# A change to a kernel

A Trainium2 kernel in Tile. Each change is traced through the code before it is run; then its result is given, and at the end why.

## The inputs

From the reference program:

~~~python
D_MODEL = 1024
BATCH = 1
SEQ = 256
DEPTH = 2
DEC_BATCH = 8
DEC_SEQ = 16
PAST_LEN = 128
CHUNK = 64
Q_BLOCK = 128
N_EVEN = (DEPTH + 1) // 2
N_ODD = DEPTH // 2
EPS = 1e-6
NEG = -1e30
D_FF = 2816
A_HEADS = 8
A_HEAD_DIM = 64
A_PAST_CHUNKS = 8
A_BAND = (A_PAST_CHUNKS + 1) * CHUNK
A_REL_CLIP = 64
B_HEADS = 4
B_HEAD_DIM = 64
T5_BUCKETS = 32
T5_MAX_DIST = 128
C_HEADS = 16
C_NOPE = 64
C_ROPE = 32
C_V = 64
C_Q_LORA = 384
C_KV_LORA = 256
ROPE_THETA = 10000.0
A_W = A_HEADS * A_HEAD_DIM
B_W = B_HEADS * 2 * B_HEAD_DIM
E_IN_W = 3 * A_W + 3 * B_W
E_OUT_W = A_W + B_W
C_IN_W = C_Q_LORA + C_KV_LORA + C_ROPE
kernel_name = 'chunked_relbias_diffattn_mla_macaron_stream_step'
F32 = jnp.float32
~~~

The reference program's inputs, by name, type and shape:

~~~text
x_prompt: float32 [1, 256, 1024]
x_sample: float32 [8, 16, 1024]
cache_a_k: float32 [1, 8, 128, 8, 64]
cache_a_v: float32 [1, 8, 128, 8, 64]
cache_b_k: float32 [1, 8, 128, 4, 128]
cache_b_v: float32 [1, 8, 128, 4, 128]
cache_c_kv: float32 [1, 8, 128, 256]
cache_c_kr: float32 [1, 8, 128, 32]
t5_bias: float32 [32, 4]
ffn1_norm: float32 [2, 1024]
ffn1_w_gu: float32 [2, 1024, 5632]
ffn1_w_down: float32 [2, 2816, 1024]
mix_norm: float32 [2, 1024]
ffn2_norm: float32 [2, 1024]
ffn2_w_gu: float32 [2, 1024, 5632]
ffn2_w_down: float32 [2, 2816, 1024]
e_w_in: float32 [1, 1024, 3072]
a_rel_bias: float32 [1, 8, 129]
b_lambda_q1: float32 [1, 64]
b_lambda_k1: float32 [1, 64]
b_lambda_q2: float32 [1, 64]
b_lambda_k2: float32 [1, 64]
b_subln: float32 [1, 128]
e_w_out: float32 [1, 1024, 1024]
c_w_in: float32 [1, 1024, 672]
c_q_norm: float32 [1, 384]
c_kv_norm: float32 [1, 256]
c_w_q_up: float32 [1, 384, 1536]
c_w_kv_up: float32 [1, 256, 2048]
c_w_out: float32 [1, 1024, 1024]
final_norm: float32 [1024]
~~~

## The kernel

This version passes the check below. Parts that the changes do not touch are left out, as marked.

~~~python
import math
from contextlib import ExitStack
from itertools import islice
import numpy as np
import concourse.bass as bass
import concourse.tile as tile
from concourse import mybir
from concourse._compat import with_exitstack
F32 = mybir.dt.float32
F32R = mybir.dt.float32r
I32 = mybir.dt.int32
AF = mybir.ActivationFunctionType
ALU = mybir.AluOpType
AX = mybir.AxisListType
PSUM = bass.MemoryType.PSUM
P = 128
D = 1024
KT = D // P
NP = 256
NS = 128
NB = 8
NT = 16
N = NP + NS
FF = 2816
FT = FF // P
PAST = 128
NK = PAST + NT
EPS = 1e-6
NEG = -1e30
BIG = 3.0e38
C_SCALE = 96.0 ** -0.5
LAM_INIT = 0.8 - 0.6 * math.exp(0.0)
CH = 1024
G_FFN1, G_MIX, G_FFN2, G_FIN, G_CQ, G_CKV, G_SUB = 0, 16, 32, 48, 56, 59, 61
G_N = 62
C_ID, C_COMB, C_BM, C_M0, C_TE, C_TO = 0, 128, 192, 200, 202, 586
C_N = 970
def weave(*parts):
    live = [[0, n, g] for n, g in parts]
    while live:
        it = min(live, key=lambda p: p[0] / p[1])
        it[0] += 1
        if next(it[2], live) is live:
            live.remove(it)
def staged(n, *stages):
    kept = [None] * n
    for step in range(n + len(stages) - 1):
        for s in range(len(stages) - 1, -1, -1):
            i = step - s
            if 0 <= i < n:
                kept[i] = stages[s](i, kept[i])
        yield
@with_exitstack
def trunk(ctx, tc, I, O):
    nc = tc.nc
    pool = lambda name, bufs=1, **kw: ctx.enter_context(tc.tile_pool(name=name, bufs=bufs, **kw))
# ... lines 57 to 59 left out
    wspl = pool("wspl", 3)
    nrm = pool("nrm")
    tmp = pool("tmp", 2)
    ps_a = pool("ps_a", 3, space=PSUM)
    ps_s = pool("ps_s", 2, space=PSUM)
    ps_t = pool("ps_t", 1, space=PSUM)
    ps_l = pool("ps_l", 2, space=PSUM)
    def acc_tile():
        return ps_a.tile([P, 512], F32, name="acc")
    ring = [(ps_a, "acc"), (ps_s, "S"), (ps_a, "acc"), (ps_l, "L"), (ps_a, "acc"), (ps_s, "S"), (ps_l, "L")]
    at = [0]
    def ring_tile():
        p, n = ring[at[0] % len(ring)]
        at[0] += 1
        return p.tile([P, 512], F32, name=n)
    def mm(out, l, r, start, stop):
        nc.tensor.matmul(out, lhsT=l, rhs=r, start=start, stop=stop)
    def mm3(out, w, x, start, stop):
        mm(out, w[0], x[0], start, False)
        mm(out, w[0], x[1], False, False)
        mm(out, w[1], x[0], False, stop)
    def split(src, h, l, eng=None):
        nc.scalar.copy(out=h, in_=src)
        (eng or nc.vector).tensor_tensor(out=l, in0=src, in1=h.bitcast(F32), op=ALU.subtract)
    def load_w(src, n=CH, parts=1, eng=None):
        raw = wraw.tile([P, CH], F32, name="raw")
        h = wspl.tile([P, CH], F32R, name="wh")
        l = wspl.tile([P, CH], F32R, name="wl")
        for i in range(parts):
            sl = slice(i * n // parts, (i + 1) * n // parts)
            nc.sync.dma_start(out=raw[:, sl], in_=src[:, sl])
            split(raw[:, sl], h[:, sl], l[:, sl], eng)
        return h, l
    def blk(w, i, n=P):
        return w[0][:, i * n:(i + 1) * n], w[1][:, i * n:(i + 1) * n]
    x = []
    gains = cons.tile([P, G_N], F32, name="gains")
    nc.sync.dma_start(out=gains, in_=I["gains"])
    first_w = []
    gu_first = I["gu0"][0:4].rearrange("c p (k n) -> p k c n", k=KT)
    for j in range(KT // 2):
        raw = wraw.tile([P, CH], F32, name="raw")
        h = wspl.tile([P, CH], F32R, name="wh")
        l = wspl.tile([P, CH], F32R, name="wl")
        for i in range(2):
            d = 2 * j + i
            sl = slice(i * 512, i * 512 + 512)
            nc.sync.dma_start(out=raw[:, sl].rearrange("p (c n) -> p c n", c=4), in_=gu_first[:, d])
            xd = resid.tile([P, N], F32, name=f"x{d}")
            nc.sync.dma_start(out=xd, in_=I["xT"][:, d])
            x.append(xd)
            if j == 0:
# ... lines 112 to 115 left out
    con = cons.tile([P, C_N], F32, name="con")
    ident = con[:, C_ID:C_ID + P]
    comb = con[:, C_COMB:C_COMB + 64]
    bmask = con[:, C_BM:C_BM + NB]
    rope_e = con[:, C_TE:C_TE + N]
    rope_o = con[:, C_TO:C_TO + N]
    ones = cons.tile([P, P], F32, name="ones")
    nc.gpsimd.memset(ones, 1.0)
    gcol = lambda i: gains[:, i:i + 1]
    wu = ring_tile()
    for _ in range(14):
        mm(wu[:, :P], ones, ones, True, True)
    def rsqrt(out, ms, shape):
        r, n = shape
        t = tmp.tile([P, N], F32, name="rs_t", bufs=1)[:r, :n]
        nc.scalar.sqrt(t, ms)
        nc.vector.reciprocal(out, t)
        nc.vector.tensor_tensor(out=t, in0=ms, in1=out, op=ALU.mult)
        nc.vector.tensor_tensor(out=t, in0=t, in1=out, op=ALU.mult)
        nc.vector.tensor_scalar(t, t, -0.5, 1.5, op0=ALU.mult, op1=ALU.add)
        nc.vector.tensor_tensor(out=out, in0=out, in1=t, op=ALU.mult)
    def rsqrt_cols(ms, n):
        out = nrm.tile([P, 16], F32, name="rc_o", bufs=2)[:, :n]
        t = tmp.tile([P, 16], F32, name="rc_t")[:, :n]
        nc.vector.tensor_scalar(t.bitcast(I32), ms.bitcast(I32), 1, None, op0=ALU.logical_shift_right)
        nc.vector.tensor_scalar(out.bitcast(I32), t.bitcast(I32), -1.0, float(0x5F3759DF), op0=ALU.mult, op1=ALU.add)
        for _ in range(3):
            nc.vector.tensor_tensor(out=t, in0=out, in1=out, op=ALU.mult)
            nc.vector.scalar_tensor_tensor(t, t, -0.5, ms, op0=ALU.mult, op1=ALU.mult)
            nc.vector.scalar_tensor_tensor(out, t, 1.5, out, op0=ALU.add, op1=ALU.mult)
        return out
    def spread(rc, c):
        ps = acc_tile()
        for i in range(N // P):
            dg = tmp.tile([P, P], F32, name="dg", bufs=3)
            nc.vector.tensor_scalar(dg, ident, rc[:, c + i:c + i + 1], None, op0=ALU.mult)
            mm(ps[:, i * P:(i + 1) * P], ones, dg, True, True)
        return ps
    class Stats:
        def __init__(self):
            self.acc = nrm.tile([P, N], F32, name="ssq", bufs=2)
            self.first = True
        def add(self, src, onpool=False):
            if onpool:
                sq = self.acc if self.first else tmp.tile([P, N], F32, name="sq")
                nc.gpsimd.tensor_tensor(out=sq, in0=src, in1=src, op=ALU.mult)
                if not self.first:
                    nc.gpsimd.tensor_tensor(out=self.acc, in0=self.acc, in1=sq, op=ALU.add)
            elif self.first:
                nc.scalar.activation(self.acc, src, AF.Square)
            else:
                sq = tmp.tile([P, N], F32, name="sq")
                nc.scalar.activation(sq, src, AF.Square)
                nc.gpsimd.tensor_tensor(out=self.acc, in0=self.acc, in1=sq, op=ALU.add)
            self.first = False
        def rstd(self, count):
            ps = ps_t.tile([P, 512], F32, name="T")
            mm(ps[:, :N], ones, self.acc, True, True)
            ms = tmp.tile([P, N], F32, name="ms", bufs=1)
            nc.vector.tensor_scalar(ms, ps[:, :N], 1.0 / count, EPS, op0=ALU.mult, op1=ALU.add)
            out = nrm.tile([P, N], F32, name="rstd")
            rsqrt(out, ms, (P, N))
            return out
        def sums(self, pc, c, src=None, start=True, stop=True):
            src = self.acc if src is None else src
            for i in range(N // P):
                mm(pc[:, c + i:c + i + 1], src[:, i * P:(i + 1) * P], ones[:, 0:1], start and (stop or i == 0),
                   stop and (start or i == 2))
    def rstd_cols(pc, *counts):
        n = 3 * len(counts)
        ms = tmp.tile([P, 16], F32, name="rc_m")[:, :n]
        for j, c in enumerate(counts):
            nc.vector.tensor_scalar(ms[:, 3 * j:3 * j + 3], pc[:, 3 * j:3 * j + 3], 1.0 / c, EPS, op0=ALU.mult, op1=ALU.add)
        return rsqrt_cols(ms, n)
    class Sub:
        def __init__(self, g):
            self.stats = Stats()
            self.h = [None] * KT
            self.l = [None] * KT
            self.g = g
        def push(self, d, onpool=False):
            if self.g is None:
                if d < KT - 1:
                    self.stats.add(x[d])
                return
            h = nrm.tile([P, N], F32R, name=f"xh{d}", tag=f"xh{d}")
            l = nrm.tile([P, N], F32R, name=f"xl{d}", tag=f"xl{d}")
            g = gcol(self.g + d)
            nc.scalar.activation(h, x[d], AF.Copy, scale=g)
            nc.vector.scalar_tensor_tensor(l, x[d], g, h.bitcast(F32), op0=ALU.mult, op1=ALU.subtract)
            self.h[d], self.l[d] = h, l
            self.stats.add(x[d], onpool)
        def k(self, d, sl=slice(0, N)):
            return self.h[d][:, sl], self.l[d][:, sl]
    def proj(sub, w, m=P, new=acc_tile):
        ps = new()
        for k in range(KT):
            mm3(ps[:m, :N], blk(w, k, m), sub.k(k), k == 0, k == KT - 1)
        return ps
    def together(sub, blocks, new=ring_tile):
        out = [new() for _ in blocks(0)]
        for k in range(KT):
            for ps, w in zip(out, blocks(k)):
                mm3(ps[:, :N], w, sub.k(k), k == 0, k == KT - 1)
        return out
    def pair(sub, w0, w1, new=ring_tile):
        return together(sub, lambda k: (blk(w0, k), blk(w1, k)), new)
    def add_resid(ps, d, coef):
        nc.vector.scalar_tensor_tensor(x[d], ps[:, :N], coef, x[d], op0=ALU.mult, op1=ALU.add)
    def ffn(sub, gu, down, g_next, pre=()):
        with tc.tile_pool(name="ffn", bufs=1) as fp, tc.tile_pool(name="ffnt", bufs=2) as ft:
            gt = []
            held = []
            rstd = None
            if pre:
                g0, u0, g1, u1 = together(sub, lambda k: [blk(pre[k // 2], 4 * (k % 2) + c) for c in range(4)])
                held = [(0, g0, u0), (1, g1, u1)]
                rstd = sub.stats.rstd(D)
            for f in range(len(held), FT):
                wg = load_w(gu[2 * f])
                if f == 0:
                    held.append((0, *pair(sub, wg, load_w(gu[1]))))
                    continue
                pg = proj(sub, wg, new=ring_tile)
                if rstd is None:
                    rstd = sub.stats.rstd(D)
                pu = proj(sub, load_w(gu[2 * f + 1]), new=ring_tile)
                held.append((f, pg, pu))
                for f_, pg, pu in held:
                    g = ft.tile([P, N], F32, name="g")
                    s = ft.tile([P, N], F32, name="s")
                    u = ft.tile([P, N], F32, name="u")
                    nc.vector.tensor_tensor(out=g, in0=pg[:, :N], in1=rstd, op=ALU.mult)
                    nc.scalar.activation(s, g, AF.Silu)
                    nc.vector.tensor_tensor(out=u, in0=pu[:, :N], in1=rstd, op=ALU.mult)
                    nc.vector.tensor_tensor(out=u, in0=u, in1=s, op=ALU.mult)
                    h = fp.tile([P, N], F32R, name=f"gh{f_}")
                    l = fp.tile([P, N], F32R, name=f"gl{f_}")
                    split(u, h, l)
                    gt.append((h, l))
                held = []
            nxt = Sub(g_next)
            for d in range(KT):
                ps = ring_tile()
                for c0 in range(0, FT, 8):
                    n = min(8, FT - c0)
                    w = load_w(down[d][:, c0 * P:(c0 + n) * P], n * P)
                    for j in range(n):
                        k = c0 + j
                        mm3(ps[:, :N], blk(w, j), gt[k], k == 0, k == FT - 1)
                add_resid(ps, d, 0.5)
                nxt.push(d)
            return nxt
    def soft_prompt(ap, S, bias, c, bufs=2):
        s = ap.tile([P, N], F32, name="sS")
        e = ap.tile([P, N], F32, name="e", bufs=bufs)
        nm = ap.tile([P, 2], F32, name="nm", bufs=4)
        sm = ap.tile([P, 2], F32, name="sm", bufs=4)
        for j, sl, bsl in ((0, slice(0, 128), slice(128, 256)), (1, slice(128, 384), slice(0, 256))):
            nc.vector.tensor_tensor_reduce(out=s[:, sl], in0=S[:, sl], in1=bias[:, bsl], scale=-c, scalar=BIG,
                                           op0=ALU.add, op1=ALU.min, accum_out=nm[:, j:j + 1])
            nc.scalar.activation(e[:, sl], s[:, sl], AF.Exp, bias=nm[:, j:j + 1], scale=-1.0,
                                 accum_out=sm[:, j:j + 1])
        nc.vector.reciprocal(sm, sm)
        return e, sm
    def normed(ap, e, rs):
        for j, sl in ((0, slice(0, 128)), (1, slice(128, 384))):
            nc.vector.tensor_scalar(e[:, sl], e[:, sl], rs[:, j:j + 1], None, op0=ALU.mult)
        return e
    def pair_out(po, v, i, wTs, ot):
        cols = [v[:, :, (2 * i + r) * 64:(2 * i + r) * 64 + 64] for r in range(2)]
        av_prompt(*[(po[64 * r:64 * r + 64], cols[r][:, 0], cols[r][:, 1], wTs[r]) for r in range(2)])
        split_to(po[:, :256], ot[i][0][:, :256], ot[i][1][:, :256])
    def scores_prompt(*heads):
        S = [ps_s.tile([P, 512], F32, name="S") for _ in heads]
        for s, (q, k) in zip(S, heads):
            mm(s[:, 0:128], q[:, 0:128], k[:, 0:128], True, True)
        for s, (q, k) in zip(S, heads):
            mm(s[:, 128:384], q[:, 128:256], k[:, 0:256], True, True)
        return S
    def transpose_prompt(ap, w, bufs=2):
        pt = ps_t.tile([P, 512], F32, name="T")
        for j in range(3):
            nc.tensor.transpose(pt[:, j * P:(j + 1) * P], w[:, j * P:(j + 1) * P], ident)
        wT = ap.tile([P, N], F32, name="wT", bufs=bufs)
        nc.scalar.copy(out=wT, in_=pt[:, :N])
        return wT
    def av_prompt(*heads):
        for out, v0, v1, wT in heads:
            mm(out[:, 0:256], v0, wT[:, 0:256], True, False)
        for out, v0, v1, wT in heads:
            mm(out[:, 128:256], v1, wT[:, 256:384], False, True)
    def split_to(src, h, l):
        nc.scalar.copy(out=h, in_=src)
        nc.vector.tensor_tensor(out=l, in0=src, in1=h.bitcast(F32), op=ALU.subtract)
    def out_half(ot, w_dram, half, finish, new=acc_tile, eng=None):
        for dp in range(KT // 2):
            w = load_w(w_dram[half, dp], eng=eng)
            for j in range(2):
                d = 2 * dp + j
                ps = new()
                for k in range(4):
                    mm3(ps[:, :N], blk(w, 4 * j + k), ot[4 * half + k], k == 0, k == 3)
                add_resid(ps, d, 1.0)
                if finish is not None:
                    finish.push(d)
                yield
    def even_mixer(sub, g_next):
        with ExitStack() as es:
            mp = es.enter_context(tc.tile_pool(name="mix", bufs=1))
            ap = es.enter_context(tc.tile_pool(name="att", bufs=2))
            ot = [(mp.tile([P, N], F32R, name=f"oh{i}", tag=f"oh{i}"),
                   mp.tile([P, N], F32R, name=f"ol{i}", tag=f"ol{i}")) for i in range(8)]
            bt = {}
            for nm, nh in (("b", 4), ("a", 8)):
                t = mp.tile([P, nh, NP], F32, name="bt_" + nm)
                nc.sync.dma_start(out=t, in_=I["bias_" + nm])
                nc.gpsimd.memset(t[0:64, :, 192:256], NEG)
                sb = mp.tile([P, NK], F32, name="sb_" + nm)
                nc.sync.dma_start(out=sb, in_=I["sbias_" + nm])
                bt[nm] = (t, sb)
            lv = mp.tile([P, 4, 64], F32, name="lv")
            LV = I["lamv"]
            nc.sync.dma_start(out=lv, in_=bass.AP(LV.tensor, LV.offset, [[0, P], [64, 4], [1, 64]]))
            lt = mp.tile([P, 64], F32, name="lt")
            le = mp.tile([P, 2], F32, name="le")
            for j in range(2):
                nc.vector.tensor_tensor(out=lt, in0=lv[:, 2 * j], in1=lv[:, 2 * j + 1], op=ALU.mult)
                nc.vector.tensor_reduce(out=le[:, j:j + 1], in_=lt, axis=AX.X, op=ALU.add)
            nc.scalar.activation(le, le, AF.Exp)
            nlam = mp.tile([P, 1], F32, name="nlam")
            nc.vector.tensor_tensor(out=nlam, in0=le[:, 1:2], in1=le[:, 0:1], op=ALU.subtract)
            nc.vector.tensor_scalar(nlam, nlam, -LAM_INIT, None, op0=ALU.add)
            sgn = mp.tile([P, 1], F32, name="sgn")
            nc.vector.scalar_tensor_tensor(sgn, con[:, C_M0 + 1:C_M0 + 2], nlam, con[:, C_M0:C_M0 + 1],
                                           op0=ALU.mult, op1=ALU.add)
            g08 = mp.tile([P, 1], F32, name="g08")
            nc.vector.tensor_scalar(g08, gcol(G_SUB), 1.0 - LAM_INIT, None, op0=ALU.mult)
            st = {}
            qkv = {}
            for nm in "ba":
                qbd = mp.tile([P, 4, NB, 32], F32, name="qbd_" + nm)
                nc.gpsimd.memset(qbd, 0.0)
                qkv[nm] = [mp.tile([P, 4, N], F32, name="q_" + nm), mp.tile([P, 4, N], F32, name="k_" + nm),
                           mp.tile([P, 3, 512], F32, name="v_" + nm), qbd]
            def project(nm, base, new=acc_tile, eng=None):
                q, k, v, qbd = qkv[nm]
                two = []
                for i in range(4):
                    if "rstd" not in st and i == 0:
                        two = pair(sub, *[load_w(I["e_in"][base + j]) for j in range(2)], new)
                    ps = two.pop(0) if two else proj(sub, load_w(I["e_in"][base + i], eng=eng), new=new)
                    if "rstd" not in st:
                        pc = acc_tile()
                        sub.stats.sums(pc, 0)
                        st["nat"] = rstd_cols(pc, D)
                        st["rstd"] = nrm.tile([P, N], F32, name="rstd")
                        nc.scalar.copy(out=st["rstd"], in_=spread(st["nat"], 0)[:, :N])
                    nc.vector.scalar_tensor_tensor(q[:, i], ps[:, :N], 0.125, st["rstd"], op0=ALU.mult, op1=ALU.mult)
                    for r in range(2):
                        nc.gpsimd.tensor_copy(out=qbd[r * 64:r * 64 + 64, i, :, r * NT:(r + 1) * NT],
                                              in_=q[r * 64:r * 64 + 64, i, NP:].rearrange("p (b t) -> p b t", b=NB))
                    yield
                for i in range(4):
                    ps = proj(sub, load_w(I["e_in"][base + 4 + i], eng=eng), new=new)
                    nc.vector.tensor_tensor(out=k[:, i], in0=ps[:, :N], in1=st["rstd"], op=ALU.mult)
                    yield
# ... lines 383 to 398 left out
            def sample(nm, nout):
                q, k, v, qbd = qkv[nm]
                sb = bt[nm][1]
                pn = ap.tile([P, NB, NT], F32, name="pn", bufs=1)
                if nm == "a":
                    po = [ps_l.tile([P, 512], F32, name="L"), ps_l.tile([P, 512], F32, name="L")]
                    pos = lambda i: po[i // 2][:, (i % 2) * 256:(i % 2) * 256 + 256]
                    w = 32
                else:
                    po = [ps_l.tile([P, 512], F32, name="L")]
# ... lines 409 to 414 left out
                def weights(b, _):
                    kb = ap.tile([P, 4, NK], F32, name="kb")
                    nc.sync.dma_start(out=kb[:, :, 0:PAST], in_=I["ck_" + nm][b].rearrange("p (i k) -> p i k", i=4))
                    nc.gpsimd.tensor_copy(out=kb[:, :, PAST:], in_=k[:, :, NP + b * NT:NP + (b + 1) * NT])
                    S = ps_s.tile([P, 512], F32, name="S")
                    for i in range(4):
                        mm(S[32 * i:32 * i + 32, :NK], qbd[:, i, b], kb[:, i], True, True)
                    s = ap.tile([P, NK], F32, name="ss")
                    e = ap.tile([P, NK], F32, name="se", bufs=3)
                    nmx = ap.tile([P, 1], F32, name="snm")
                    sm = ap.tile([P, 1], F32, name="ssm")
# ... lines 426 to 434 left out
                def turn(b, e):
                    vb = ap.tile([P, 512], F32, name="vb")
                    nc.sync.dma_start(out=vb, in_=I["cv_" + nm][b])
                    T = ps_t.tile([P, 512], F32, name="T")
                    pT = ap.tile([P, P], F32, name="pT")
                    if nm == "a":
                        nc.tensor.transpose(T[:, :P], e[:, :PAST], ident)
                    else:
                        mm(T[:, :n], e[:, :PAST], comb, True, True)
                    nc.scalar.copy(out=pT[:, :n], in_=T[:, :n])
                    return vb, pT
                def values(b, vp):
                    vb, pT = vp
                    for i in range(4):
                        mm(pos(i)[:, b * w:(b + 1) * w], vb[:, i * P:(i + 1) * P], pT[:, i * w:(i + 1) * w],
                           b == 0 and i in first, False)
                yield from staged(NB, weights, lambda b, e: e, turn, values)
                T = ps_t.tile([P, 512], F32, name="T")
                mm(T[:, :n], pn.rearrange("p b t -> p (b t)"), rc, True, True)
                pnT = ap.tile([P, P], F32, name="pnT", bufs=1)
                nc.scalar.copy(out=pnT[:, :n], in_=T[:, :n])
                for i in range(4):
                    bd = ap.tile([P, NB, 32], F32, name="bd")
# ... lines 458 to 465 left out
            bo = mp.tile([P, 4, N], F32, name="bo")
            def b_prompt():
                q, k, v, _ = qkv["b"]
                def weights(h, _):
                    S = scores_prompt(*[(q[r, h], k[r, h]) for r in (slice(0, 64), slice(64, 128))])
                    (e0, r0), (e1, r1) = [soft_prompt(ap, s, bt["b"][0][:, h], 1.0, 4) for s in S]
                    nc.vector.tensor_scalar(r1, r1, nlam, None, op0=ALU.mult)
                    for j, sl in ((0, slice(0, 128)), (1, slice(128, 384))):
                        nc.vector.tensor_scalar(e1[:, sl], e1[:, sl], r1[:, j:j + 1], None, op0=ALU.mult)
                        nc.vector.scalar_tensor_tensor(e0[:, sl], e0[:, sl], r0[:, j:j + 1], e1[:, sl],
                                                       op0=ALU.mult, op1=ALU.add)
                    return e0
                def values(h, wT):
                    po = acc_tile()
                    av_prompt((po, v[:, 0, h * P:(h + 1) * P], v[:, 1, h * P:(h + 1) * P], wT))
                    nc.scalar.copy(out=bo[:, h, 0:256], in_=po[:, :256])
                yield from staged(4, weights, lambda h, e: transpose_prompt(ap, e, 3), values)
            def b_norm():
                pc = acc_tile()
                for h in range(4):
                    sq = tmp.tile([P, N], F32, name="sq")
# ... lines 487 to 491 left out
                for h in range(4):
                    rb = tmp.tile([P, N], F32, name="rb", tag="sq")
# ... lines 494 to 496 left out
            def a_prompt():
                q, k, v, _ = qkv["a"]
                S = {}
                def weights(h, _):
                    i = h // 2
                    if h % 2 == 0:
                        S[h], S[h + 1] = scores_prompt(*[(q[r, i], k[r, i]) for r in (slice(0, 64), slice(64, 128))])
                    return normed(ap, *soft_prompt(ap, S[h], bt["a"][0][:, h], 1.0, 4))
                wTs = {}
                def turn(h, e):
                    wTs[h] = transpose_prompt(ap, e, 3)
                def values(h, _):
                    if h % 2:
                        pair_out(acc_tile(), v, h // 2, [wTs[h - 1], wTs[h]], ot)
                yield from staged(8, weights, lambda h, e: e, turn, values)
            def a_out(i, po):
                p3 = po.rearrange("p (b w) -> p b w", b=NB)
                for r in range(2):
                    rr = slice(64 * r, 64 * r + 64)
                    o3 = [t[rr, 256:].rearrange("p (b t) -> p b t", b=NB) for t in ot[i]]
                    split_to(p3[rr, :, r * NT:(r + 1) * NT], o3[0], o3[1])
            def b_all():
                yield from sample("b", lambda i, po: nc.scalar.copy(out=bo[:, i, 256:], in_=po))
# ... lines 520 to 527 left out
    def mla_mixer(sub, g_next):
        with ExitStack() as es:
            mp = es.enter_context(tc.tile_pool(name="mla", bufs=1))
            ap = es.enter_context(tc.tile_pool(name="matt", bufs=2))
            bmsk = mp.tile([P, NP], F32, name="cmask")
            nc.gpsimd.memset(bmsk, 0.0)
            nc.gpsimd.memset(bmsk[0:64, 192:256], NEG)
            wkT = mp.tile([P, 8, 256], F32, name="wkT", tag="pall")
            nc.sync.dma_start(out=wkT, in_=I["wkT"])
            wv = mp.tile([P, 2, 2, 512], F32, name="wv")
            nc.sync.dma_start(out=wv, in_=I["wv"])
            kr4s = mp.tile([P, NB, NK], F32, name="kr4s")
# ... lines 540 to 544 left out
            slot = lambda shape, dt, name, tag: mp.tile(shape, dt, name=name, tag=tag)
# ... lines 546 to 560 left out
            ckv = mp.tile([P, 2, N], F32, name="ckv")
# ... lines 562 to 571 left out
            kr4 = mp.tile([P, N], F32, name="kr4")
# ... lines 573 to 595 left out
            qq = [[nrm.tile([P, N], F32, name=f"q{t}{i}", tag=f"x{t}{i}") for i in range(KT)] for t in "hl"]
            qrs = mp.tile([P, 2, NB, 8, NT], F32, name="qrs")
# ... lines 598 to 607 left out
            ke = mp.tile([P, 8, NP], F32, name="ke")
            ko = mp.tile([P, 8, NP], F32, name="ko")
# ... lines 610 to 621 left out
            vv = mp.tile([P, 2, 1024], F32, name="vv")
            for hf in range(2):
                wh = wspl.tile([P, CH], F32R, name="wh")
                wl = wspl.tile([P, CH], F32R, name="wl")
                split(wv[:, hf].rearrange("p a b -> p (a b)"), wh, wl)
                for t in range(2):
                    ps = acc_tile()
                    for ct in range(2):
                        cs = ckl(ct, slice(t * P, (t + 1) * P))
                        wb = blk((wh, wl), ct, 512)
                        mm(ps, cs[0], wb[0], ct == 0, False)
                        mm(ps, cs[0], wb[1], False, False)
                        mm(ps, cs[1], wb[0], False, ct == 1)
                    nc.scalar.copy(out=vv[:, t, hf * 512:(hf + 1) * 512], in_=ps)
            ot = [(mp.tile([P, N], F32R, name=f"oh{i}", tag=f"oh{i}"),
                   mp.tile([P, N], F32R, name=f"ol{i}", tag=f"ol{i}")) for i in range(8)]
            qa = mp.tile([P, 2, 2, NB, 8, NT], F32, name="qa")
            for r in range(2):
                rr = slice(64 * r, 64 * r + 64)
                for ct in range(2):
                    for g in range(2):
                        ps = acc_tile()
                        for j in range(4):
                            i = 4 * g + j
                            mm(ps[:, j * P:(j + 1) * P], wkT[rr, i, ct * P:(ct + 1) * P], qq[r][i][rr, NP:], True, True)
                        for j in range(4):
                            nc.scalar.copy(out=qa[:, r, ct, :, 4 * g + j],
                                           in_=ps[:, j * P:(j + 1) * P].rearrange("p (b t) -> p b t", b=NB))
            pn = mp.tile([P, 2, NB, NT], F32, name="pn")
            pall = mp.tile([P, NB, 2 * P], F32, name="pall")
            ckn = mp.tile([P, 256], F32, name="ckn")
            T = ps_t.tile([P, 512], F32, name="T")
            for ct in range(2):
                nc.tensor.transpose(T[:, ct * P:(ct + 1) * P], ckv[:, ct, NP:], ident)
            nc.scalar.copy(out=ckn, in_=T[:, :256])
            def scores():
                def weights(b, _):
                    cb = ap.tile([P, 2, NK], F32, name="cb")
                    nc.sync.dma_start(out=cb[:, :, :PAST], in_=I["cckvT"][b].rearrange("p (i k) -> p i k", i=2))
                    nc.gpsimd.tensor_copy(out=cb[:, :, PAST:], in_=ckv[:, :, NP + b * NT:NP + (b + 1) * NT])
                    S = acc_tile()
                    for r in range(2):
                        so = S[:, r * NK:(r + 1) * NK]
                        for ct in range(2):
                            mm(so, qa[:, r, ct, b].rearrange("p i t -> p (i t)"), cb[:, ct], ct == 0, False)
                        mm(so, qrs[:, r, b].rearrange("p i t -> p (i t)"), kr4s[:, b], False, True)
                    mx = ap.tile([P, 2], F32, name="mx")
                    sm = ap.tile([P, 2], F32, name="smx")
                    e = ap.tile([P, 2, NK], F32, name="se")
# ... lines 671 to 673 left out
                    for r in range(2):
                        nc.scalar.activation(e[:, r], S[:, r * NK:(r + 1) * NK], AF.Exp, bias=mx[:, r:r + 1],
                                             scale=C_SCALE, accum_out=sm[:, r:r + 1])
                    nc.vector.reciprocal(sm, sm)
                    for r in range(2):
                        nc.vector.tensor_scalar(pn[:, r, b], e[:, r, PAST:], sm[:, r:r + 1], None, op0=ALU.mult)
                        nc.vector.tensor_scalar(e[:, r, :PAST], e[:, r, :PAST], sm[:, r:r + 1], None, op0=ALU.mult)
                    return e
                def turn(b, e):
                    T = ps_t.tile([P, 512], F32, name="T")
                    for r in range(2):
                        nc.tensor.transpose(T[:, r * P:(r + 1) * P], e[:, r, :PAST], ident)
                    nc.scalar.copy(out=pall[:, b], in_=T[:, :256])
                yield from staged(NB, weights, turn)
            def values():
                T = ps_t.tile([P, 512], F32, name="T")
                for r in range(2):
                    nc.tensor.transpose(T[:, r * P:(r + 1) * P], pn[:, r].rearrange("p b t -> p (b t)"), ident)
                pnT = mp.tile([P, 256], F32, name="pnT", tag="kr4")
                nc.scalar.copy(out=pnT, in_=T[:, :256])
                ac = mp.tile([P, 2, 2, 8, NB, NT], F32, name="ac", tag="qa")
                yield
                for b in range(NB):
                    cn = ap.tile([P, 256], F32, name="cn", tag="cb")
                    nc.sync.dma_start(out=cn, in_=I["cckv"][b])
                    bd = ap.tile([P, 256], F32, name="bd")
                    nc.vector.tensor_scalar(bd, pnT, bmask[:, b:b + 1], None, op0=ALU.mult)
                    ps = acc_tile()
                    for ct in range(2):
                        so = ps[:, ct * 256:(ct + 1) * 256]
                        mm(so, cn[:, ct * P:(ct + 1) * P], pall[:, b], True, False)
                        mm(so, ckn[:, ct * P:(ct + 1) * P], bd, False, True)
                    nc.scalar.copy(out=ac[:, :, :, :, b].rearrange("p c r i t -> p (c r i) t"),
                                   in_=ps.rearrange("p (s t) -> p s t", t=NT))
                    yield
                for g in range(2):
                    ps = acc_tile()
                    for j in range(4):
                        i = 4 * g + j
                        for ct in range(2):
                            for r in range(2):
                                h = 2 * i + r
                                mm(ps[64 * r:64 * r + 64, j * P:(j + 1) * P],
                                   wv[:, h // 8, ct, (h % 8) * 64:(h % 8) * 64 + 64],
                                   ac[:, ct, r, i].rearrange("p b t -> p (b t)"), ct == 0, ct == 1)
# ... lines 719 to 722 left out
            def prompt():
                def weights(h, _):
                    i, r = h // 2, h % 2
                    S, = scores_prompt((qq[r][i], kk[r][:, i]))
                    return normed(ap, *soft_prompt(ap, S, bmsk, C_SCALE, 3))
                wTs = {}
                def turn(h, e):
                    wTs[h] = transpose_prompt(ap, e, 3)
                def values(h, _):
                    if h % 2:
                        pair_out(ps_l.tile([P, 512], F32, name="L"), vv, h // 2, [wTs[h - 1], wTs[h]], ot)
                yield from staged(16, weights, lambda h, e: e, turn, values)
            def sample():
                yield from scores()
                yield from values()
            nxt = Sub(g_next)
            weave((20, sample()), (19, prompt()))
            weave((8, out_half(ot, I["c_out"], 0, None, ring_tile)))
            weave((8, out_half(ot, I["c_out"], 1, nxt, ring_tile)))
            return nxt
    sub = Sub(G_FFN1)
    for d in range(KT):
        sub.push(d)
    nc.sync.dma_start(out=con, in_=I["con"])
    sub = ffn(sub, I["gu0"], I["dn0"], G_MIX, first_w)
    sub = even_mixer(sub, G_FFN2)
    sub = ffn(sub, I["gu1"], I["dn1"], G_FFN1 + 8)
    sub = ffn(sub, I["gu2"], I["dn2"], G_MIX + 8)
    sub = mla_mixer(sub, G_FFN2 + 8)
    sub = ffn(sub, I["gu3"], I["dn3"], None)
    sq = tmp.tile([P, N], F32, name="sq")
    nc.scalar.sqrt(sq[:, 0:1], ones[:, 0:1])
    nc.scalar.activation(sq, x[KT - 1], AF.Square)
    pc = acc_tile()
    sub.stats.sums(pc, 0, stop=False)
    sub.stats.sums(pc, 0, sq, start=False)
    ms = tmp.tile([P, 16], F32, name="rc_m")[:, :3]
    nc.vector.tensor_scalar(ms, pc[:, :3], 1.0 / D, EPS, op0=ALU.mult, op1=ALU.add)
    rc = nrm.tile([P, 16], F32, name="rc_o", bufs=2)[:, :3]
    rsqrt(rc, ms, (P, 3))
    rb = spread(rc, 0)
    for d in range(KT):
        y = nrm.tile([P, N], F32, name=f"y{d}", tag=f"xh{d}")
        nc.vector.scalar_tensor_tensor(y, x[d], gcol(G_FIN + d), rb[:, :N], op0=ALU.mult, op1=ALU.mult)
        nc.sync.dma_start(out=O["y"][d * P:(d + 1) * P], in_=y)
T5_EDGES = np.array([1, 2, 3, 4, 5, 6, 7, 8, 12, 16, 23, 32, 46, 64, 91])
def _consts():
    c = np.zeros((P, C_N), np.float32)
    c[:, C_ID:C_ID + P] = np.eye(P)
    h, m, t = np.meshgrid(np.arange(4), np.arange(2), np.arange(NT), indexing="ij")
    c[(h * 32 + m * NT + t).ravel(), C_COMB + (h * NT + t).ravel()] = 1.0
    c[np.arange(P), C_BM + np.arange(P) // NT] = 1.0
    m = (np.arange(P) // NT) % 2
    c[:, C_M0] = m == 0
    c[:, C_M0 + 1] = m == 1
    pos = np.concatenate([np.arange(NP), PAST + np.tile(np.arange(NT), NB)]).astype(np.float32)
    inv = np.float32(10000.0) ** (-np.arange(16, dtype=np.float32) / np.float32(16))
    ang = pos[None, :] * inv[:, None]
    cos, sin = np.cos(ang.astype(np.float64)), np.sin(ang.astype(np.float64))
    cs = np.concatenate([cos, cos, -sin, sin], 0).astype(np.float32)
    c[:64, C_TE:C_TE + N] = 1.0
    c[64:, C_TE:C_TE + N] = cs
    c[:64, C_TO:C_TO + N] = cs
    c[64:, C_TO:C_TO + N] = 1.0
    return c
def _host(i):
    A = {k: np.asarray(v) for k, v in i.items()}
    f = np.ascontiguousarray
    o = {}
    xx = np.concatenate([A["x_prompt"][0], A["x_sample"].reshape(NS, D)], 0)
    o["xT"] = f(xx.T.reshape(KT, P, N).transpose(1, 0, 2))
    cols = [A["ffn1_norm"], A["mix_norm"], A["ffn2_norm"], A["final_norm"], A["c_q_norm"], A["c_kv_norm"], A["b_subln"]]
    o["gains"] = f(np.concatenate([a.reshape(-1, P) for a in cols], 0).T)
    o["con"] = _consts()
    for l in range(2):
        for n, nm in enumerate(("ffn1", "ffn2")):
            g = A[nm + "_w_gu"][l].reshape(KT, P, 2, FT, P).transpose(3, 2, 1, 0, 4)
            o[f"gu{2 * l + n}"] = f(g).reshape(2 * FT, P, KT * P)
            d = A[nm + "_w_down"][l].reshape(FT, P, KT, P).transpose(2, 1, 0, 3)
            o[f"dn{2 * l + n}"] = f(d).reshape(KT, P, FF)
    e = A["e_w_in"][0].reshape(KT, P, 6, 4, P)
    o["e_in"] = f(e[:, :, [0, 1, 3, 4]].transpose(2, 3, 1, 0, 4)).reshape(16, P, KT * P)
    o["e_v"] = f(e[:, :, [2, 5]].transpose(2, 1, 0, 3, 4)).reshape(2, P, KT * 512)
    for nm, w in (("e_out", A["e_w_out"][0]), ("c_out", A["c_w_out"][0])):
        o[nm] = f(w.reshape(2, 4, P, 4, 2, P).transpose(0, 3, 2, 4, 1, 5)).reshape(2, 4, P, CH)
    c = A["c_w_in"][0].reshape(KT, P, 672)
    o["c_in"] = f(c[:, :, :640].reshape(KT, P, 5, P).transpose(2, 1, 0, 3)).reshape(5, P, KT * P)
    kr = c[:, :, 640:]
    o["c_kr"] = f(np.concatenate([kr, kr[:, :, 16:], kr[:, :, :16]], 2).transpose(1, 0, 2)).reshape(P, KT * 64)
    q = A["c_w_q_up"][0].reshape(3, P, 8, 2, 96)
    nope, r = q[..., :64], q[..., 64:]
    s = np.concatenate([r[..., 16:], r[..., :16]], -1)
    ev = np.concatenate([nope, r, s], -1)[:, :, :, 0]
    od = np.concatenate([r, s, nope], -1)[:, :, :, 1]
    o["q_up"] = f(np.stack([ev, od], 3).transpose(2, 1, 3, 0, 4)).reshape(8, P, 768)
    kv = A["c_w_kv_up"][0].reshape(2, P, 16, 2, 64)
    wk, wv = kv[:, :, :, 0], kv[:, :, :, 1]
    o["wk"] = f(wk.reshape(2, P, 2, 4, P).transpose(2, 1, 3, 0, 4)).reshape(2, P, CH)
    o["wkT"] = f(wk.reshape(256, 8, P).transpose(2, 1, 0))
    o["wv"] = f(wv.reshape(2, P, 2, 512).transpose(1, 2, 0, 3))
    for nm in "ab":
        ck = A[f"cache_{nm}_k"][0].reshape(NB, PAST, 4, P)
        o["ck_" + nm] = f(ck.transpose(0, 3, 2, 1)).reshape(NB, P, 512)
        o["cv_" + nm] = f(A[f"cache_{nm}_v"][0].reshape(NB, PAST, 512))
    cc = A["cache_c_kv"][0]
    o["cckv"] = f(cc)
    o["cckvT"] = f(cc.reshape(NB, PAST, 2, P).transpose(0, 3, 2, 1)).reshape(NB, P, 256)
    o["ckr"] = f(np.tile(A["cache_c_kr"][0].transpose(2, 0, 1), (4, 1, 1)))
    o["lamv"] = f(np.concatenate([A["b_lambda_q1"], A["b_lambda_k1"], A["b_lambda_q2"], A["b_lambda_k2"]], 0))
# ... lines 832 to 834 left out
    tabs = {"a": np.pad(ra[:, ::-1], ((0, 0), (191, 63)), mode="edge"), "b": f(A["t5_bias"][idx].T)}
    for nm, R in tabs.items():
        w = np.lib.stride_tricks.sliding_window_view(R, NP, axis=1)[:, ::-1]
        o["bias_" + nm] = f(w.transpose(1, 0, 2))
        w = w[:, :NT, :NK]
        if nm == "b":
            w = np.repeat(w, 2, axis=0)
        o["sbias_" + nm] = f(w.reshape(P, NK))
    return o
_OUT = {"y": (D, N), "ak": (512, N), "av": (N, 512), "bk": (512, N), "bv": (N, 512), "ckv": (256, N), "ckr": (32, N)}
def kernel(**inputs):
    import concourse.bacc as _bacc
    from concourse.bass_utils import run_bass_kernel_spmd as _run
    nc = _bacc.Bacc("TRN2", target_bir_lowering=False, num_devices=1)
    arrays = _host(inputs)
    I = {k: nc.dram_tensor(k, v.shape, F32, kind="ExternalInput").ap() for k, v in arrays.items()}
    O = {k: nc.dram_tensor("o_" + k, s, F32, kind="ExternalOutput").ap() for k, s in _OUT.items()}
    with tile.TileContext(nc) as tc:
        trunk(tc, I, O)
    r = _run(nc, [arrays], core_ids=[0]).results[0]
    g = {k: np.asarray(r["o_" + k]) for k in _OUT}
    T = {k: np.ascontiguousarray(g[k].T) for k in ("y", "ak", "bk", "ckv", "ckr")}
    T["av"], T["bv"] = g["av"], g["bv"]
    shp = {"ak": (8, 64), "av": (8, 64), "bk": (4, 128), "bv": (4, 128), "ckv": (256,), "ckr": (32,)}
    out = [T["y"][:NP].reshape(1, NP, D), T["y"][NP:].reshape(NB, NT, D)]
    for k in shp:
        out.append(np.ascontiguousarray(T[k][:NP]).reshape((1, 1, NP) + shp[k]))
    for k in shp:
        out.append(np.ascontiguousarray(T[k][NP:]).reshape((1, NB, NT) + shp[k]))
    return tuple(out)
~~~

## The check

Each version is built for the chip and then run in the instruction-level simulator with its race detector on. The run must end, and the outputs must be finite and agree with the reference within bounds. A version can fail by a data race, a semaphore race, a deadlock, NaN or inf, wrong values, a read of memory that it has not written, or a refusal by the build. The simulator fills memory that was never written with NaN and refuses most reads of bytes that still belong to an earlier tile. Tile gives a tile its slot at its first write; tiles of one tag take their slots in the order in which the code first writes them, while other ready work may be reordered; a deadlock over slots is found when the kernel is built.

## Change 1, to the kernel above

~~~diff
--- before.py
+++ after.py
@@ -31,8 +31,8 @@
 C_SCALE = 96.0 ** -0.5
 LAM_INIT = 0.8 - 0.6 * math.exp(0.0)
 CH = 1024
-G_FFN1, G_MIX, G_FFN2, G_FIN, G_CQ, G_CKV, G_SUB = 0, 16, 32, 48, 56, 59, 61
-G_N = 62
+G_FFN1, G_MIX, G_FFN2, G_CQ, G_CKV, G_SUB = 0, 16, 32, 48, 51, 53
+G_N = 54
 C_ID, C_COMB, C_BM, C_M0, C_TE, C_TO = 0, 128, 192, 200, 202, 586
 C_N = 970
 def weave(*parts):
@@ -194,10 +194,6 @@
             self.l = [None] * KT
             self.g = g
         def push(self, d, onpool=False):
-            if self.g is None:
-                if d < KT - 1:
-                    self.stats.add(x[d])
-                return
             h = nrm.tile([P, N], F32R, name=f"xh{d}", tag=f"xh{d}")
             l = nrm.tile([P, N], F32R, name=f"xl{d}", tag=f"xl{d}")
             g = gcol(self.g + d)
@@ -222,6 +218,52 @@
         return together(sub, lambda k: (blk(w0, k), blk(w1, k)), new)
     def add_resid(ps, d, coef):
         nc.vector.scalar_tensor_tensor(x[d], ps[:, :N], coef, x[d], op0=ALU.mult, op1=ALU.add)
+    def down_tokens(gt, down):
+        TT, HF = N // P, D // 512
+        gfin = nrm.tile([P, D], F32, name="gfin")
+        GF = I["gfin"]
+        nc.sync.dma_start(out=gfin, in_=bass.AP(GF.tensor, GF.offset, [[0, P], [1, D]]))
+        ps = [[ring_tile() for _ in range(HF)] for _ in range(TT)]
+        def residual(t):
+            for d in range(KT):
+                j = d % 4
+                nc.tensor.matmul(ps[t][d // 4][:, j * P:(j + 1) * P], lhsT=x[d][:, t * P:(t + 1) * P], rhs=ident,
+                                 start=j == 0, stop=False, is_transpose=True)
+        def add(t, k, w, halves=range(HF)):
+            hs = [a[:, t * P:(t + 1) * P] for a in gt[k]]
+            for hf in halves:
+                wb = blk(w, hf, 512)
+                mm(ps[t][hf], hs[0], wb[0], False, False)
+                mm(ps[t][hf], hs[0], wb[1], False, False)
+                mm(ps[t][hf], hs[1], wb[0], False, k == FT - 1)
+        def finish(t):
+            sm = tmp.tile([P, HF], F32, name="fs")
+            for hf in range(HF):
+                sq = tmp.tile([P, 512], F32, name="fq")
+                nc.scalar.activation(sq, ps[t][hf], AF.Square, accum_out=sm[:, hf:hf + 1])
+            ms = tmp.tile([P, 16], F32, name="rc_m")[:, :1]
+            nc.vector.tensor_tensor(out=ms, in0=sm[:, 0:1], in1=sm[:, 1:2], op=ALU.add)
+            nc.vector.tensor_scalar(ms, ms, 1.0 / D, EPS, op0=ALU.mult, op1=ALU.add)
+            rc = rsqrt_cols(ms, 1)
+            y = nrm.tile([P, D], F32, name=f"y{t}")
+            nc.scalar.activation(y[:, 512:], ps[t][1], AF.Copy, scale=rc)
+            nc.vector.scalar_tensor_tensor(y[:, :512], ps[t][0], rc, gfin[:, :512], op0=ALU.mult, op1=ALU.mult)
+            nc.sync.dma_start(out=O["y"][t * P:(t + 1) * P, :512], in_=y[:, :512])
+            nc.vector.tensor_tensor(out=y[:, 512:], in0=y[:, 512:], in1=gfin[:, 512:], op=ALU.mult)
+            nc.sync.dma_start(out=O["y"][t * P:(t + 1) * P, 512:], in_=y[:, 512:])
+        late = 2
+        for k in range(FT - late):
+            w = load_w(down[k])
+            for t in range(TT):
+                if k == 0:
+                    residual(t)
+                add(t, k, w)
+        ws = [load_w(down[k]) for k in range(FT - late, FT)]
+        for t in range(TT):
+            for hf in range(HF):
+                for k, w in zip(range(FT - late, FT), ws):
+                    add(t, k, w, [hf])
+            finish(t)
     def ffn(sub, gu, down, g_next, pre=()):
         with tc.tile_pool(name="ffn", bufs=1) as fp, tc.tile_pool(name="ffnt", bufs=2) as ft:
             gt = []
@@ -247,13 +289,19 @@
                     u = ft.tile([P, N], F32, name="u")
                     nc.vector.tensor_tensor(out=g, in0=pg[:, :N], in1=rstd, op=ALU.mult)
                     nc.scalar.activation(s, g, AF.Silu)
-                    nc.vector.tensor_tensor(out=u, in0=pu[:, :N], in1=rstd, op=ALU.mult)
+                    if g_next is None:
+                        nc.vector.scalar_tensor_tensor(u, pu[:, :N], 0.5, rstd, op0=ALU.mult, op1=ALU.mult)
+                    else:
+                        nc.vector.tensor_tensor(out=u, in0=pu[:, :N], in1=rstd, op=ALU.mult)
                     nc.vector.tensor_tensor(out=u, in0=u, in1=s, op=ALU.mult)
                     h = fp.tile([P, N], F32R, name=f"gh{f_}")
                     l = fp.tile([P, N], F32R, name=f"gl{f_}")
                     split(u, h, l)
                     gt.append((h, l))
                 held = []
+            if g_next is None:
+                down_tokens(gt, down)
+                return None
             nxt = Sub(g_next)
             for d in range(KT):
                 ps = ring_tile()
@@ -749,22 +797,7 @@
     sub = ffn(sub, I["gu1"], I["dn1"], G_FFN1 + 8)
     sub = ffn(sub, I["gu2"], I["dn2"], G_MIX + 8)
     sub = mla_mixer(sub, G_FFN2 + 8)
-    sub = ffn(sub, I["gu3"], I["dn3"], None)
-    sq = tmp.tile([P, N], F32, name="sq")
-    nc.scalar.sqrt(sq[:, 0:1], ones[:, 0:1])
-    nc.scalar.activation(sq, x[KT - 1], AF.Square)
-    pc = acc_tile()
-    sub.stats.sums(pc, 0, stop=False)
-    sub.stats.sums(pc, 0, sq, start=False)
-    ms = tmp.tile([P, 16], F32, name="rc_m")[:, :3]
-    nc.vector.tensor_scalar(ms, pc[:, :3], 1.0 / D, EPS, op0=ALU.mult, op1=ALU.add)
-    rc = nrm.tile([P, 16], F32, name="rc_o", bufs=2)[:, :3]
-    rsqrt(rc, ms, (P, 3))
-    rb = spread(rc, 0)
-    for d in range(KT):
-        y = nrm.tile([P, N], F32, name=f"y{d}", tag=f"xh{d}")
-        nc.vector.scalar_tensor_tensor(y, x[d], gcol(G_FIN + d), rb[:, :N], op0=ALU.mult, op1=ALU.mult)
-        nc.sync.dma_start(out=O["y"][d * P:(d + 1) * P], in_=y)
+    ffn(sub, I["gu3"], I["dn3"], None)
 T5_EDGES = np.array([1, 2, 3, 4, 5, 6, 7, 8, 12, 16, 23, 32, 46, 64, 91])
 def _consts():
     c = np.zeros((P, C_N), np.float32)
@@ -791,7 +824,7 @@
     o = {}
     xx = np.concatenate([A["x_prompt"][0], A["x_sample"].reshape(NS, D)], 0)
     o["xT"] = f(xx.T.reshape(KT, P, N).transpose(1, 0, 2))
-    cols = [A["ffn1_norm"], A["mix_norm"], A["ffn2_norm"], A["final_norm"], A["c_q_norm"], A["c_kv_norm"], A["b_subln"]]
+    cols = [A["ffn1_norm"], A["mix_norm"], A["ffn2_norm"], A["c_q_norm"], A["c_kv_norm"], A["b_subln"]]
     o["gains"] = f(np.concatenate([a.reshape(-1, P) for a in cols], 0).T)
     o["con"] = _consts()
     for l in range(2):
@@ -800,6 +833,8 @@
             o[f"gu{2 * l + n}"] = f(g).reshape(2 * FT, P, KT * P)
             d = A[nm + "_w_down"][l].reshape(FT, P, KT, P).transpose(2, 1, 0, 3)
             o[f"dn{2 * l + n}"] = f(d).reshape(KT, P, FF)
+    o["dn3"] = f(A["ffn2_w_down"][1]).reshape(FT, P, D)
+    o["gfin"] = f(A["final_norm"]).reshape(1, D)
     e = A["e_w_in"][0].reshape(KT, P, 6, 4, P)
     o["e_in"] = f(e[:, :, [0, 1, 3, 4]].transpose(2, 3, 1, 0, 4)).reshape(16, P, KT * P)
     o["e_v"] = f(e[:, :, [2, 5]].transpose(2, 1, 0, 3, 4)).reshape(2, P, KT * 512)
@@ -841,7 +876,7 @@
             w = np.repeat(w, 2, axis=0)
         o["sbias_" + nm] = f(w.reshape(P, NK))
     return o
-_OUT = {"y": (D, N), "ak": (512, N), "av": (N, 512), "bk": (512, N), "bv": (N, 512), "ckv": (256, N), "ckr": (32, N)}
+_OUT = {"y": (N, D), "ak": (512, N), "av": (N, 512), "bk": (512, N), "bv": (N, 512), "ckv": (256, N), "ckr": (32, N)}
 def kernel(**inputs):
     import concourse.bacc as _bacc
     from concourse.bass_utils import run_bass_kernel_spmd as _run
@@ -853,8 +888,8 @@
         trunk(tc, I, O)
     r = _run(nc, [arrays], core_ids=[0]).results[0]
     g = {k: np.asarray(r["o_" + k]) for k in _OUT}
-    T = {k: np.ascontiguousarray(g[k].T) for k in ("y", "ak", "bk", "ckv", "ckr")}
-    T["av"], T["bv"] = g["av"], g["bv"]
+    T = {k: np.ascontiguousarray(g[k].T) for k in ("ak", "bk", "ckv", "ckr")}
+    T["y"], T["av"], T["bv"] = g["y"], g["av"], g["bv"]
     shp = {"ak": (8, 64), "av": (8, 64), "bk": (4, 128), "bv": (4, 128), "ckv": (256,), "ckr": (32,)}
     out = [T["y"][:NP].reshape(1, NP, D), T["y"][NP:].reshape(NB, NT, D)]
     for k in shp:
~~~

### Trace

1. Hunks in order.
   - Constants: `G_FIN` goes, `G_CQ, G_CKV, G_SUB` become 48, 51, 53, and `G_N` becomes 54.
   - `Sub.push`: the `self.g is None` branch goes.
   - `down_tokens` is new. It takes six `ring_tile()` banks, `nrm` tiles `gfin` and `y0`..`y2` of [128,1024], and `tmp` tiles `fs` [128,2] and `fq` [128,512]. It also uses `rc_m`, `rc_o`, `rc_t` and the `wh`/`wl` slots.
   - `ffn`: for `g_next is None` the factor 0.5 goes into `u`, and the function returns after `down_tokens`.
   - Tail of `trunk`: the old final norm goes.
   - `_host`: `final_norm` leaves `cols`; `dn3` becomes (22,128,1024); `gfin` is (1,1024).
   - `_OUT["y"]` becomes (N, D), and the host transpose of `y` goes.

2. Gain columns. `ffn1`, `mix` and `ffn2` take 16 each, which is 48. `c_q_norm` has 384/128 = 3 columns at 48, `c_kv_norm` has 2 at 51, and `b_subln` has 1 at 53, total 54. The removed tail held the printed use of `G_FIN`. The largest `Sub` base is `G_FFN2 + 8` = 40, so columns 40..47. These agree.

3. Weight layout. `o["dn3"]` is first written in the loop and then replaced by `f(A["ffn2_w_down"][1]).reshape(FT, P, D)`. `load_w(down[k])` copies [128,1024] whose row p is hidden unit 128k+p. `gt[k]` has the same row order, because `gu` is laid out by block f and inner n. The `f == 0` case is held and drained with f = 1, so `gt` is 0..21. For k = 0, `blk(w, 1, 512)` is columns 512..1023. For k = 21 the same holds. Each product is [tokens 128, channels 512], the shape wanted.

4. PSUM slots. `ring` has seven entries: acc three times, S twice, L twice. Any six consecutive entries use at most 3, 2 and 2 slots, matching `ps_a` 3, `ps_s` 2, `ps_l` 2. The six tiles are made in order t, hf and first written in that order by `residual(t)`. The earlier `pg`/`pu` tiles are read by vector instructions that do not depend on the new six. `finish` takes no PSUM tile. No slot cycle exists.

5. Does the residual survive in the bank? For d = 0, j = 0, the transpose has `start=True`: bits of the bank clear, columns 0..127 are written. For d = 1..3, `start=False` meets clear bits and overwrites columns 128..511. d = 4 begins the second bank. The Trainium skill (PSUM) says an fp32 transpose set the bit on its outputs; the never-accumulating rule is for 1- and 2-byte elements. `x[d]` and `ident` are fp32, so `mm(..., False, False)` adds onto the transpose. `out = in.T @ identity` places tokens on partitions and channel 128d+n in its column. The closing matmul is k = 21 with `hs[1], wb[0]`, and only it carries stop. F32R operands with 512 moving columns already appear in the `vv` code.

6. Scaling. Formerly `add_resid(ps, d, 0.5)`. Now `u = pu * 0.5 * rstd`, so every `gt` is halved and the residual enters at 1.0. The sum is the same.

7. Late weights. k = 0..19 go through the main loop; `ws` then holds two pairs of `wh`/`wl`, and `wspl` has three slots per tag. Neither load waits on the late matmuls. For t = 0, hf = 0 runs k = 20, 21, then hf = 1 the same, then `finish(0)`. The raw slots are released by the splits. No hang.

8. `finish`. Scalar Square reads each bank with `accum_out` into `sm[:, hf]`. `ms` adds both columns, then scales by 1/1024 and adds EPS. `rsqrt_cols(ms, 1)` does three Newton steps on [128,1]. `scale=rc` is a per-partition operand, as `scale=g` is in `push`. Scalar reads `ps[t][1]` while vector reads `ps[t][0]`: different banks. Both wait on `rc`, hence on both Squares. `gfin` is written by a DMA with partition step 0 before its first read. Both halves of `y` are written before their own DMA. The host now takes [384,1024] rows directly. Values and ordering close.

9. SBUF space: growth is 4096 (`gfin`) + 3 × 4096 (`y`) in `nrm`, and 2 × 2048 + 2 × 32 in `tmp`, 20544 bytes. The old `y` tiles used `tag=f"xh{d}"` and cost nothing, so nothing is given back except 32 bytes of gains. Does it fit beside the mixers, given that `nrm` and `tmp` are open for the whole kernel?

10. Whole-kernel pools after the change, bytes per partition.
    - cons: 224 + 3904 + 512 = 4640.
    - resid: 8 × 1536 = 12288.
    - wspl: 3 × 2 × 4096 = 24576.
    - nrm: rc_o 128, ssq 3072, rstd 1536, xh and xl 24576, new 16384, total 45696.
    - tmp: rs_t 1536, rc_t 128, dg 1536, sq 3072, ms 1536, rc_m 128, new 4160, total 12096.
    - Sum 99296, without `wraw`, whose count is left out (at least one slot of 4096).

11. Even mixer.
    - mix: ot 24576, bias tables 12288, sb 1152, lv 1024, lt 256, small ones 128, qbd 8192, q/k/v 36864, bo 6144, total 90624.
    - att: sS 3072, e 6144, nm and sm 256, wT 4608, pn 512, kb 4608, ss 1152, se 1728, snm/ssm 128, vb 4096, pT 1024, pnT 512, bd 2048, total 29888.
    - Together 120512. With step 10: 219808, and 223904 with one `wraw` slot.

12. MLA.
    - mla: cmask 1024, pall 8192, wv 8192, kr4s 4608, ckv 3072, kr4 1536, qrs 8192, ke/ko 16384, vv 8192, ot 24576, qa 16384, pn 1024, ckn 1024, total 102400.
    - matt: 3072 + 4608 + 256 + 4608 + 2304 + 128 + 2304 + 2048 = 19328.
    - Together 121728, and 225120 with the pools above and one raw slot.

13. The Trainium skill (SBUF) gives 224 KiB active less 16 KiB for DMA descriptor scratch: about 208 KiB, 212992 bytes. The earlier version gives 204576 with one raw slot in the MLA phase, or 208672 with two, and fits. The new sum exceeds 212992 by 12128 in the MLA phase even with one raw slot, and by 10912 in the even mixer. The shared tags `pall`, `kr4`, `qa` fit a kernel already close to the limit.

14. Could the late tiles borrow the space left by the closed `mla` pool? They are first written after it closes, but they belong to `nrm` and `tmp`, opened through `ctx.enter_context` at the top and holding their slots per tag beside the mixer pools. If slots were placed only at the time of need with no reservation by the pool, this fault would vanish; the printed code does not settle that.

15. Weighing. The arithmetic, PSUM accumulation, ring use and host layout hold; the riskiest of them is the transpose-seeded accumulation, closed by `start=j == 0` and the fp32 written-bit rule. The one open fault is space: about 20 KiB of new whole-kernel tags where at most some 8 KiB was free. The build is forecast to refuse the kernel for lack of SBUF space.

Verdict before the run: the build refuses it (chance of passing: 37 in 100).

### Result

The version was refused by the build.

~~~text
ValueError: Not enough space for pool "att" with 29.1875 kb per partition, max_allocated=0 in MemoryType.SB. There was 10.375 kb per partition left
  Pool allocated at kernel.py:374
  line 888, in kernel: trunk(tc, I, O)
~~~

## Trying a fix

Steps 9 and 11 found it: the message's 29.1875 kb for "att" is step 11's 29888 bytes, and 10.375 kb is left. The whole-kernel tags `gfin`, `y0`..`y2`, `fq` and `fs` take 20544 bytes. All must live only in the last ffn's pools, since the MLA phase is tighter still.

~~~diff
--- before.py
+++ after.py
@@ -219,7 +219,7 @@
     def add_resid(ps, d, coef):
         nc.vector.scalar_tensor_tensor(x[d], ps[:, :N], coef, x[d], op0=ALU.mult, op1=ALU.add)
-    def down_tokens(gt, down):
+    def down_tokens(fp, ft, gt, down):
         TT, HF = N // P, D // 512
-        gfin = nrm.tile([P, D], F32, name="gfin")
+        gfin = fp.tile([P, D], F32, name="gfin")
         GF = I["gfin"]
         nc.sync.dma_start(out=gfin, in_=bass.AP(GF.tensor, GF.offset, [[0, P], [1, D]]))
@@ -238,7 +238,7 @@
                 mm(ps[t][hf], hs[1], wb[0], False, k == FT - 1)
         def finish(t):
-            sm = tmp.tile([P, HF], F32, name="fs")
+            sm = ft.tile([P, HF], F32, name="fs")
             for hf in range(HF):
-                sq = tmp.tile([P, 512], F32, name="fq")
+                sq = ft.tile([P, 512], F32, name="fq")
                 nc.scalar.activation(sq, ps[t][hf], AF.Square, accum_out=sm[:, hf:hf + 1])
             ms = tmp.tile([P, 16], F32, name="rc_m")[:, :1]
@@ -246,5 +246,5 @@
             nc.vector.tensor_scalar(ms, ms, 1.0 / D, EPS, op0=ALU.mult, op1=ALU.add)
             rc = rsqrt_cols(ms, 1)
-            y = nrm.tile([P, D], F32, name=f"y{t}")
+            y = fp.tile([P, D], F32, name=f"y{t}")
             nc.scalar.activation(y[:, 512:], ps[t][1], AF.Copy, scale=rc)
             nc.vector.scalar_tensor_tensor(y[:, :512], ps[t][0], rc, gfin[:, :512], op0=ALU.mult, op1=ALU.mult)
@@ -301,5 +301,5 @@
                 held = []
             if g_next is None:
-                down_tokens(gt, down)
+                down_tokens(fp, ft, gt, down)
                 return None
             nxt = Sub(g_next)
~~~

The mixers regain 20544 bytes. In the last ffn, `ffn` becomes 67584 + 16384 = 83968 bytes and `ffnt` 9216 + 4160 = 13376. With 78752 for the whole-kernel pools this is 176096, which leaves about 36 KB below 212992 for `wraw`, likely three slots. Slot counts stay as they were. The remaining risk is a fault hidden by the refusal, chiefly the fp32 transposes with `start=False` that seed the accumulation. Chance of passing: 85 in 100.

The patched version passed the check.

The run confirms that the space fault is cured and that the fp32 transposes with `start=False` pass the check; the patched version was not run on a chip. "All must live only in the last ffn's pools" is too strong: a pool opened in `down_tokens` is another place. The likely three `wraw` slots are a guess at a left-out line.

## Why change 1 failed

A pool's whole size must be free when it is placed, beside every pool still open; this rule comes from the message, the tile sizes from the code. `nrm` and `tmp` are opened through `ctx.enter_context` and stay open under the mixers. Before the change the old tail's `y` tiles used `tag=f"xh{d}"` and so took slots already counted.

On a chip. The build refuses this version, so no program exists and nothing reaches a chip.

The trace in hindsight. The forecast of a refusal was right. Steps 9 to 11 decided it.

Step 13's "204576 with one raw slot in the MLA phase, or 208672 with two" leaves out the 32 bytes of `gains`: 225120 − 20544 + 32 is 204608, and 208704 with two.

By the message and the tile sizes, the even mixer had 1248 bytes to spare before the change. Steps 11 to 13 count one `wraw` slot, and step 13 also two, because that pool is left out; under the limit of about 208 KiB the message leaves room for likely three.

Step 14's doubt is settled: the space counts while the outer pools are open, and the patched version, which takes it only inside the last `ffn`, passes.

To carry over. When a change adds tags or slots to a pool that stays open for the whole kernel, or makes a tag's largest tile larger, add the new bytes to the phase with the largest inner pools, even if the tiles are used only at the end; scratch of one phase fits better in a pool opened by that phase.
